# A change to a kernel

A Trainium2 kernel in Tile for eight cores. Each change is traced through the code before it is run; then its result is given, and at the end why.

## The inputs

From the reference program:

~~~python
D_MODEL = 1024
BATCH = 1
SEQ = 256
DEPTH = 1
DEC_BATCH = 1
DEC_SEQ = 512
PAST_LEN = 128
GRID_W = 64
MIX_WIDTH = D_MODEL
NA_HEADS = 8
NA_HEAD_DIM = 64
NA_WIDTH = NA_HEADS * NA_HEAD_DIM
NA_ROWS = 8
NA_COLS = 16
RET_HEADS = 4
RET_HEAD_DIM = 128
RET_WIDTH = RET_HEADS * RET_HEAD_DIM
RET_CHUNK = 128
ROPE_BASE = 10000.0
IN_COLS = 3 * NA_WIDTH + 4 * RET_WIDTH
PEER_HEADS = 8
PEER_QDIM = 256
PEER_HALF = PEER_QDIM // 2
N_KEYS = 128
N_EXPERTS = N_KEYS * N_KEYS
PEER_TOPK = 16
PEER_BLOCK = 128
EPS = 1e-6
kernel_name = 'hymba_na_retnet_peer_encoder'
_drawn_inputs = setup_float32
def setup_float32(seed: int = 0) -> dict:
    key = jax.random.key(0)
    ks = jax.random.split(key, 16)
    f32 = jnp.float32
    base = 1.0 - 2.0 ** (-5.0 - jnp.arange(RET_HEADS, dtype=f32))
    logit = jnp.log(base) - jnp.log1p(-base)
    return {
        'x_prompt': jax.random.normal(ks[0], (BATCH, SEQ, D_MODEL), f32),
        'x_sample': jax.random.normal(ks[1], (DEC_BATCH, DEC_SEQ, D_MODEL), f32),
        'norm1_g': 1.0 + 0.02 * jax.random.normal(ks[2], (DEPTH, D_MODEL), f32),
        'w_in': jax.random.normal(ks[3], (DEPTH, D_MODEL, IN_COLS), f32) * D_MODEL ** -0.5,
        'na_rpb': 0.1 * jax.random.normal(ks[4], (DEPTH, NA_HEADS, 2 * NA_ROWS - 1, 2 * NA_COLS - 1), f32),
        'ret_decay_fwd': logit[None, :] + 0.1 * jax.random.normal(ks[5], (DEPTH, RET_HEADS), f32),
        'ret_decay_bwd': logit[None, :] + 0.1 * jax.random.normal(ks[6], (DEPTH, RET_HEADS), f32),
        'ret_norm_g': 1.0 + 0.02 * jax.random.normal(ks[7], (DEPTH, RET_WIDTH), f32),
        'w_out': jax.random.normal(ks[8], (DEPTH, MIX_WIDTH, D_MODEL), f32) * MIX_WIDTH ** -0.5,
        'norm2_g': 1.0 + 0.02 * jax.random.normal(ks[9], (DEPTH, D_MODEL), f32),
        'peer_w_q': jax.random.normal(ks[10], (DEPTH, D_MODEL, PEER_HEADS * PEER_QDIM), f32) * D_MODEL ** -0.5,
        'peer_sub_keys': jax.random.normal(ks[11], (DEPTH, PEER_HEADS, 2, N_KEYS, PEER_HALF), f32) * PEER_HALF ** -0.5,
        'peer_u': jax.random.normal(ks[12], (DEPTH, N_EXPERTS, D_MODEL), f32) * D_MODEL ** -0.5,
        'peer_v': 0.5 * jax.random.normal(ks[13], (DEPTH, N_EXPERTS, D_MODEL), f32),
        'final_g': 1.0 + 0.02 * jax.random.normal(ks[14], (D_MODEL,), f32),
    }
def setup_float32(seed=0):
    import zlib
    import numpy as np
    out = dict(_drawn_inputs(seed))
    spreads = {}
    factors = {}
    for name, (base, spread) in spreads.items():
        noise = np.random.default_rng([zlib.crc32(name.encode()), seed]).standard_normal(out[name].shape)
        drawn = base * np.exp(spread * noise) if base else spread * noise
        out[name] = __import__('jax').numpy.asarray(drawn.astype(out[name].dtype))
    for name, factor in factors.items():
        out[name] = (out[name] * factor).astype(out[name].dtype)
    return out
def setup_inputs():
    return {k: jnp.asarray(v).astype(jnp.bfloat16) for k, v in setup_float32(0).items()}
~~~

## The kernel

This version passes the check below. Parts that the changes do not touch are left out, as marked.

~~~python
import math
import numpy as np
import concourse.bass as bass
from concourse import mybir
BF = mybir.dt.bfloat16
H = mybir.dt.float16
F32 = mybir.dt.float32
I16 = mybir.dt.int16
I32 = mybir.dt.int32
ACT = mybir.ActivationFunctionType
ALU = mybir.AluOpType
AX = mybir.AxisListType
GROUPS = [list(range(8))]
EPS = 1e-6
NEG = -30000.0
def input_shard_spec():
    chip = ("core_a", "core_b", "hbm")
    return {"peer_u": (None, chip, None), "peer_v": (None, chip, None)}
def _consts():
    inv = 1.0 / (10000.0 ** (np.arange(0, 128, 2, dtype=np.float64) / 128.0))
    pos = np.arange(512, dtype=np.float64)
    ang = np.concatenate([inv, inv])[:, None] * pos[None, :]
    cos = np.cos(ang)
    sin = np.sin(ang)
    sin[64:] *= -1.0
    rotq, diff = [], []
    p = np.arange(128)
    for par in range(2):
        qp = np.concatenate([32 * r + 16 * par + np.arange(16) for r in range(8)])
        qs = np.concatenate([64 * r + 32 * par + np.arange(32) for r in range(8)])
        idx = np.concatenate([qp, qs])
        rotq.append(np.concatenate([cos[:, idx], sin[:, idx]], axis=1))
        ms = np.arange(14) - 6
        ds = (64 * ms[:, None] + np.arange(32)[None, :] + 32 * par).reshape(-1)
        mp = np.arange(12) - 4
        dp = (32 * mp[:, None] + np.arange(16)[None, :] + 16 * par).reshape(-1)
        d = np.concatenate([ds, dp])[None, :] - p[:, None]
        diff.append(np.concatenate([np.maximum(d, 0), np.maximum(-d, 0)], axis=1))
    c = np.arange(64)
    cs = np.clip(c - 8, 0, 48)
    inside = (c[None, :] >= cs[:, None]) & (c[None, :] < cs[:, None] + 16)
    mask = np.where(inside, 0.0, NEG)
    mask = np.concatenate([mask, mask], axis=0)[::-1]
    main = np.concatenate(
        [np.eye(128), np.tile(np.arange(128.0)[None, :], (128, 1)), mask, np.eye(128)[::-1], cos, sin], axis=1
    )
    return (
        main.astype(np.float16),
        np.stack(rotq).astype(np.float16),
        np.stack(diff).astype(np.int16),
        np.tile(np.repeat(np.arange(128), 8).astype(np.float16)[None, :], (128, 1)),
    )
def kernel(tc, ins, outs):
    nc = tc.nc
    c_main, c_rotq, c_diff, c_iota8 = _consts()
    d_main = nc.inline_tensor(c_main, name="c_main")
    d_rotq = nc.inline_tensor(c_rotq, name="c_rotq")
    d_diff = nc.inline_tensor(c_diff, name="c_diff")
    d_iota8 = nc.inline_tensor(c_iota8, name="c_iota8")
    pid = nc.partition_id()
    head = pid // 2
    par = pid % 2
    xp, xs = ins["x_prompt"][0], ins["x_sample"][0]
    w_in = ins["w_in"][0].rearrange("(k p) c -> p k c", p=128)
    with (
        tc.sbuf_pool(name="keep", bufs=1) as keep,
        tc.psum_pool(name="psa", bufs=4) as psa,
        tc.psum_pool(name="psb", bufs=4) as psb,
    ):
        cm = keep.tile([128, 1472], H, name="cm")
        ident = cm[:, 0:128]
        flip = cm[:, 320:448]
        id32 = keep.tile([128, 128], F32, name="id32")
        iota32 = keep.tile([128, 128], I32, name="iota32")
        ut = keep.tile([128, 8, 2048], BF, name="ut", tag="ut")
        wq = keep.tile([128, 8, 2048], BF, name="wq", tag="wq")
        keysT = keep.tile([128, 2048], BF, name="keysT")
        fgb = keep.tile([96, 1024], BF, name="fgb")
        x2 = keep.tile([96, 1024], F32, name="x2")
        h2T = keep.tile([128, 8, 96], H, name="h2T")
        h2all = keep.tile([128, 8, 768], H, name="h2all", tag="h2all")
        cn = keep.tile([96, 1], F32, name="cn")
        mhalf = keep.tile([128, 8], F32, name="mhalf")
        nc.gpsimd.memset(mhalf[:], -0.5)
        def rsqrt(out, in_, n, scale):
            m = in_.shape[1]
            t = keep.tile([128, 8], F32, name="rs_t", tag="rs_t", bufs=4)
            nc.vector.tensor_scalar(t[0:n, 0:m], in_, scale, EPS, ALU.mult, ALU.add)
            nc.gpsimd.tensor_tensor(out, t[0:n, 0:m], mhalf[0:n, 0:m], ALU.pow)
        epst = keep.tile([128, 1], F32, name="epst")
        nc.gpsimd.memset(epst[:], EPS)
        def rsqrt_act(out, in_, p, scale):
            root = nc.scalar.activation(out, in_, ACT.Sqrt, scale=scale, bias=epst[p, :])
            nc.vector.reciprocal(out, out)
            return root
        def warm(rhs, lhsT, n):
            jp = psb.tile([128, 512], F32, name="jp", tag="b")
            for _ in range(n):
                nc.tensor.matmul(jp[0 : lhsT.shape[1], 0 : rhs.shape[1]], lhsT, rhs, start=True, stop=True)
        def after(ld, trig, why):
            tc.add_manual_dep(
                ld.ins,
                trig.ins.name,
                mybir.DependencyInfo(mybir.DependencyClass.Sync, mybir.DependencyReason.DATA),
                reason=why,
            )
        with tc.sbuf_pool(name="early", bufs=1) as ea:
            tab = ea.tile([128, 1], F32, name="tab")
            nc.scalar.activation(tab[:], epst[:], ACT.Sqrt)
            rp = ea.tile([16, 128], BF, name="rp")
            nc.vector.memset(rp[:], 0.0)
            nc.sync.dma_start(out=rp[1:16, 48:79], in_=ins["na_rpb"][0, bass.ds(pid, 1)].rearrange("a r c -> (a r) c"))
            xo = ea.tile([96, 1024], BF, name="xo")
            nc.scalar.dma_start(out=xo[32:96, :], in_=xs[bass.ds(pid * 64, 64), :])
            nc.sync.dma_start(out=xo[0:32, :], in_=xp[bass.ds(pid * 32, 32), :])
            g1b = ea.tile([96, 1024], BF, name="g1b")
            nc.sync.dma_start(out=g1b[:], in_=ins["norm1_g"][0:1, :].partition_broadcast(96))
            nc.sync.dma_start(out=cm[:, 0:448], in_=d_main[:, 0:448])
            dec = ea.tile([128, 2], BF, name="dec")
            nc.gpsimd.dma_start(out=dec[:, 0:1], in_=ins["ret_decay_fwd"][0:1, bass.ds(head, 1)].partition_broadcast(128))
            nc.gpsimd.dma_start(out=dec[:, 1:2], in_=ins["ret_decay_bwd"][0:1, bass.ds(head, 1)].partition_broadcast(128))
            ng = ea.tile([128, 1], BF, name="ng")
            nc.gpsimd.dma_start(out=ng[:], in_=ins["ret_norm_g"][0, bass.ds(head * 128, 128)].unsqueeze(1))
            d_rp = nc.dram_tensor("d_rp", [1, 16, 128], BF)
            nc.sync.dma_start(out=d_rp[0], in_=rp[:])
            w = ea.tile([128, 8, 704], BF, name="w")
            def load_na(s):
                return nc.sync.dma_start(out=w[:, :, 64 * s : 64 * s + 64], in_=w_in[:, :, bass.ds(512 * s + 64 * pid, 64)])
            def load_ret(j, s):
                return nc.sync.dma_start(
                    out=w[:, :, 192 + 128 * j : 320 + 128 * j],
                    in_=w_in[:, :, bass.ds(1536 + 512 * s + 128 * head, 128)],
                )
            load_na(0)
            load_na(1)
            load_ret(1, 1)
            t2 = ea.tile([128, 15, 64], BF, name="t2")
            rp_ap = d_rp[:, :, :]
            for half in range(2):
                nc.sync.dma_start(
                    out=t2[64 * half : 64 * half + 64, :, :],
                    in_=bass.AP(rp_ap.tensor, 128 * half, [[1, 64], [128, 15], [1, 64]]),
                )
            h1 = ea.tile([96, 1024], H, name="h1", tag="xh")
            h1T = ea.tile([128, 8, 96], H, name="h1T")
            hTs = [ea.tile([128, 8, 384], H, name=f"hT{hf}") for hf in range(2)]
            ssq = ea.tile([96, 2], F32, name="ssq")
            ssum = ea.tile([96, 1], F32, name="ssum")
            rstd = ea.tile([96, 1], F32, name="rstd")
            junk = ea.tile([96, 1024], BF, name="junk", tag="junk")
            xg = ea.tile([96, 1024], F32, name="xg", tag="pT512")
            nc.scalar.activation(junk[:, 0:512], xo[:, 0:512], ACT.Square, accum_out=ssq[:, 0:1])
            nc.vector.scalar_tensor_tensor(
                junk[:, 512:1024], xo[:, 512:1024], 1.0, xo[:, 512:1024], ALU.mult, ALU.mult, accum_out=ssq[:, 1:2]
            )
            nc.vector.tensor_tensor(ssum[:], ssq[:, 0:1], ssq[:, 1:2], ALU.add)
            rsqrt_act(rstd[:], ssum[:], slice(0, 96), 1.0 / 1024)
            for hf in range(2):
                hs = slice(hf * 512, (hf + 1) * 512)
                nc.vector.tensor_tensor(xg[:, hs], xo[:, hs], g1b[:, hs], ALU.mult)
            identb = ea.tile([96, 96], BF, name="identb")
            ones32 = ea.tile([96, 128], F32, name="ones32")
            onesb = ea.tile([128, 1], BF, name="onesb")
# ... lines 164 to 168 left out
            ptx = psb.tile([128, 8, 128], BF, name="ptx", tag="b")
            for k in range(8):
                nc.tensor.transpose(ptx[:, k, 0:96], xo[:, k * 128 : (k + 1) * 128], identb[:])
            for hf in range(2):
                pt = psb.tile([128, 8, 128], H, name="pt", tag="b")
                hs = slice(hf * 512, (hf + 1) * 512)
                nc.vector.tensor_scalar(h1[:, hs], xg[:, hs], rstd[:], None, ALU.mult)
                for k in range(4 * hf, 4 * hf + 4):
                    nc.tensor.transpose(pt[:, k, 0:96], h1[:, k * 128 : (k + 1) * 128], ident[0:96, 0:96])
                if hf == 0:
                    nc.scalar.copy(h1T[:, 0:4, :], pt[:, 0:4, 0:96])
                else:
                    h1_done = nc.vector.tensor_copy(h1T[:, 4:8, :], pt[:, 4:8, 0:96])
            xoT = ea.tile([128, 768], BF, name="xoT")
            s1 = ea.tile([96, 1], F32, name="s1")
            dg = ea.tile([96, 96], F32, name="dg")
            why = "behind the norm"
            after(nc.vector.tensor_copy(xoT[:].rearrange("p (k t) -> p k t", k=8), ptx[:, :, 0:96]), h1_done, why)
            after(nc.vector.tensor_scalar(s1[:], rstd[:], 1.0, None, ALU.min), h1_done, why)
            nc.vector.tensor_scalar(dg[:], id32[0:96, 0:96], s1[:], None, ALU.mult)
            warm(cm[:, 0:448], h1T[:, 3, :], 8)
            with tc.collective(replica_groups=GROUPS, shared_outs=[t[:] for t in hTs], sems=2) as cc:
                incs = [
# ... lines 192 to 199 left out
                for hf in range(2):
                    cc.wait_inc(cc.sems[hf], incs[hf], acquire=[hTs[hf][:]])
                trig0 = cc.last_trigger
            h4s = [t[:].rearrange("p r (k t) -> p r k t", k=4) for t in hTs]
            why = "loads behind the gather of the rows"
            after(nc.sync.dma_start(out=cm[:, 448:1472], in_=d_main[:, 448:1472]), h1_done, why)
            after(load_ret(2, 0), h1_done, why)
            rotq = ea.tile([128, 768], H, name="rotq")
            after(nc.sync.dma_start(out=rotq[:], in_=d_rotq[bass.ds(par, 1)].rearrange("a p c -> (a p) c")), h1_done, why)
            after(load_ret(3, 3), h1_done, why)
            diff = ea.tile([128, 1280], I16, name="diff")
            after(nc.sync.dma_start(out=diff[:], in_=d_diff[bass.ds(par, 1)].rearrange("a p c -> (a p) c")), h1_done, why)
            after(load_na(2), h1_done, why)
            after(load_ret(0, 2), h1_done, why)
            t2m = ea.tile([128, 15, 64], H, name="t2m")
            nc.vector.tensor_tensor(t2m[:], t2[:], cm[:, 256:320].unsqueeze(1).broadcast_to([128, 15, 64]), ALU.add)
            keys_rows = ins["peer_sub_keys"][0].rearrange("h s n c -> (h s n) c")
            after(nc.sync.dma_start_transpose(out=keysT[:].unsqueeze(1), in_=keys_rows), trig0, why)
            after(nc.sync.dma_start_transpose(out=ut[:, :, 0:256], in_=ins["peer_u"][0, 0:256, :]), trig0, why)
            wo = ea.tile([128, 8, 1024], BF, name="wo")
            wo_src = ins["w_out"][0].rearrange("(k p) d -> p k d", p=128)
            for k in range(2):
                after(nc.sync.dma_start(out=wo[:, 4 * k : 4 * k + 4, :], in_=wo_src[:, 4 * k : 4 * k + 4, :]), trig0, why)
            g2T = ea.tile([128, 8], BF, name="g2T")
            after(nc.sync.dma_start(out=g2T[:], in_=ins["norm2_g"][0].rearrange("(k p) -> p k", p=128)), trig0, why)
            wq_src = ins["peer_w_q"][0].rearrange("(k p) c -> p k c", p=128)
            def load_wq(c, trig):
                after(
                    nc.sync.dma_start(out=wq[:, :, c * 256 : (c + 1) * 256], in_=wq_src[:, :, c * 256 : (c + 1) * 256]),
                    trig,
                    "weights of the queries",
                )
            for c in range(3):
                load_wq(c, trig0)
            nd = ea.tile([128, 2], F32, name="nd")
            ab = ea.tile([128, 2], F32, name="ab")
            lg = ea.tile([128, 2], F32, name="lg")
            after(nc.vector.tensor_scalar(nd[:], dec[:], -1.0, None, ALU.mult), h1_done, "decays behind the norm")
            nc.vector.tensor_tensor(ab[:], nd[:], dec[:], ALU.max)
            nc.scalar.activation(ab[:], ab[:], ACT.Exp, scale=-1.0)
            nc.scalar.activation(ab[:], ab[:], ACT.Ln, bias=1.0)
            nc.scalar.activation(tab[:], ab[:, 0:1], ACT.Tanh)
            nc.vector.tensor_scalar(nd[:], dec[:], 0.0, None, ALU.min)
            nc.vector.tensor_tensor(lg[:], nd[:], ab[:], ALU.subtract)
            lsc = ea.tile([128, 1], F32, name="lsc")
            nc.vector.memset(lsc[:], -0.5 * math.log(128.0))
            ngh = ea.tile([128, 1], F32, name="ngh")
            after(nc.vector.tensor_scalar(ngh[:], ng[:], 0.5, None, ALU.mult), h1_done, "gain behind the norm")
            dmat = ea.tile([128, 640], H, name="dmat")
            dback = ea.tile([128, 640], H, name="dback")
            blocks = ((0, 256), (256, 512))
            def rows_of(k, t0):
                h = h4s[k // 4]
                return h[:, :, k % 4, 0:32] if t0 == 0 else h[:, :, k % 4, 32:96]
            hqp = ea.tile([128, 8, 8, 16], H, name="hqp")
            hqs = ea.tile([128, 8, 8, 32], H, name="hqs")
            hN = ea.tile([128, 8, 768], H, name="hN", tag="hN")
            for hf in range(2):
                ks = slice(4 * hf, 4 * hf + 4)
                h4 = h4s[hf]
                nc.vector.tensor_copy(hN[:, ks, 256:768].rearrange("p k (r t) -> p r k t", r=8), h4[:, :, :, 32:96])
                nc.gpsimd.tensor_copy(hN[:, ks, 0:256].rearrange("p k (r t) -> p r k t", r=8), h4[:, :, :, 0:32])
                nc.gpsimd.tensor_copy(hqp[:, ks], h4[:, :, :, bass.ds(par * 16, 16)].rearrange("p r k t -> p k r t"))
                nc.gpsimd.tensor_copy(hqs[:, ks], h4[:, :, :, bass.ds(par * 32 + 32, 32)].rearrange("p r k t -> p k r t"))
            send1 = ea.tile([128, 8, 144], H, name="send1")
            recv1 = ea.tile([128, 8, 144], H, name="recv1")
            nc.gpsimd.memset(send1[64:128, :, 0:96], 0.0)
            qT = ea.tile([64, 768], H, name="qT")
            kT = ea.tile([64, 768], H, name="kT")
            rkT = ea.tile([128, 768], H, name="rkT")
            rqT = ea.tile([128, 384], H, name="rqT")
            sg = ea.tile([128, 384], F32, name="sg")
            v = ea.tile([128, 6, 192], H, name="v")
            pTs = [ea.tile([128, tn // 128, tn], H, name="pT", tag=f"pT{tn}") for _, tn in blocks]
            sts = [ea.tile([128, 2, 128], H, name="st0"), ea.tile([128, 4, 256], H, name="st1")]
            mv = ea.tile([128, 3, 2], F32, name="mv")
            rr = ea.tile([128, 3], F32, name="rr")
            def bank():
                return psb.tile([128, 512], F32, name="psj", tag="b")
            def project(ps, c0, t0, tn, hf):
                for k in range(4 * hf, 4 * hf + 4):
                    mm = nc.tensor.matmul(ps[:, 0:tn], w[:, k, c0 : c0 + 128], rows_of(k, t0), start=k == 0, stop=k == 7)
                return mm
            def split_qk(ps, t0, tn):
                nc.scalar.mul(qT[:, t0 : t0 + tn], ps[0:64, 0:tn], 0.125)
                nc.vector.tensor_copy(kT[:, t0 : t0 + tn], ps[64:128, 0:tn])
            def rotate(out, ps, n, cos, sin):
                t0_ = ea.tile([128, 512], H, name="t0", tag="t0", bufs=2)
                t1 = ea.tile([128, 512], H, name="t1", tag="t1", bufs=2)
                t3 = ea.tile([128, 512], H, name="t3", tag="t3", bufs=2)
                nc.scalar.copy(t0_[:, 0:n], ps[:, 0:n])
                nc.vector.tensor_tensor(t3[0:64, 0:n], t0_[64:128, 0:n], sin[64:128], ALU.mult)
                nc.vector.tensor_tensor(t3[64:128, 0:n], t0_[0:64, 0:n], sin[0:64], ALU.mult)
                nc.vector.tensor_tensor(t1[:, 0:n], t0_[:, 0:n], cos, ALU.mult)
                return nc.vector.tensor_tensor(out, t1[:, 0:n], t3[:, 0:n], ALU.add)
            def rotate_rk(ps, t0, tn):
                rotate(rkT[:, t0 : t0 + tn], ps, tn, cm[:, 448 : 448 + tn], cm[:, 960 : 960 + tn])
            def project_q(ps, c0):
                for q, o, n in ((hqp, 0, 128), (hqs, 128, 256)):
                    for k in range(8):
                        nc.tensor.matmul(ps[:, o : o + n], w[:, k, c0 : c0 + 128], q[:, k, :, :], start=k == 0, stop=k == 7)
            def project_v(n):
                ps = bank()
                for k in range(8):
                    nc.tensor.matmul(ps[:, 0:192], hN[:, k, n * 128 : (n + 1) * 128], w[:, k, 128:320], start=k == 0, stop=k == 7)
                return nc.scalar.copy(v[:, n, :], ps[:, 0:192])
            def na_scores(t0, tn, a):
                rows = tn // 64
                s_ps = psa.tile([128, 512], F32, name="s_ps", tag="a")
                s0 = 7 - 2 * a
                bias = nc.tensor.matmul(s_ps[:, 0:tn], flip, t2m[:, s0 : s0 + rows, :].rearrange("p r c -> p (r c)"), start=True, stop=False)
                after(bias, half_done, "bias behind the first half")
                nc.tensor.matmul(s_ps[:, 0:tn], qT[:, t0 + a * 128 : t0 + (a + 1) * 128], kT[:, t0 : t0 + tn], start=False, stop=True)
                nm = ea.tile([128, 1], F32, name="nm", tag="nm", bufs=4)
                sm = ea.tile([128, 1], F32, name="sm", tag="sm", bufs=6)
                mx = nc.vector.tensor_reduce(nm[:], s_ps[:, 0:tn], AX.X, ALU.max, negate=True)
                pr = ea.tile([128, tn], H, name="pr", tag=f"pr{tn}", bufs=tn // 128)
                ex = nc.scalar.activation(pr[:, 0:tn], s_ps[:, 0:tn], ACT.Exp, bias=nm[:], accum_out=sm[:])
                return pr, sm, ex, mx
            def na_scale(tn, pr, sm, *_):
                nc.vector.reciprocal(sm[:], sm[:])
                return nc.vector.tensor_scalar(pr[:, 0:tn], pr[:, 0:tn], sm[:], None, ALU.mult)
            def na_probs(t0, tn, a, pr, sm, *_):
                nt = tn // 128
                pt = psb.tile([128, 8, 128], H, name="pt", tag="b")
                for kt in range(nt):
                    nc.tensor.transpose(pt[:, kt, :], pr[:, kt * 128 : (kt + 1) * 128], ident)
                (nc.vector.tensor_copy if t0 == 0 else nc.scalar.copy)(pTs[t0 // 256][:, 0:nt, a * 128 : (a + 1) * 128], pt[:, 0:nt, :])
            def na_out(t0, tn):
                nt = tn // 128
                o_ps = psa.tile([128, 512], F32, name="o_ps", tag="a")
                for kt in range(nt):
                    mm = nc.tensor.matmul(
                        o_ps[0:64, 0:tn], v[:, t0 // 128 + kt, 0:64], pTs[t0 // 256][:, kt, 0:tn], start=kt == 0, stop=kt == nt - 1
                    )
                c0 = 0 if t0 == 0 else 32
                nc.scalar.copy(send1[0:64, :, c0 : c0 + tn // 8], o_ps[0:64, 0:tn].rearrange("p (r i) -> p r i", r=8))
                return mm
            def ret_scores(t0, kt):
                q0, qn = (0, 128) if t0 == 0 else (128, 256)
                s_ps = psa.tile([128, 512], F32, name="s_ps", tag="a")
                nc.tensor.matmul(s_ps[:, 0:qn], rkT[:, t0 + kt * 128 : t0 + (kt + 1) * 128], rqT[:, q0 : q0 + qn], start=True, stop=True)
                off = 448 + 16 * (4 - 4 * kt) if t0 == 0 else 32 * (6 - 2 * kt)
                st = nc.vector.tensor_tensor(sts[t0 // 256][:, kt, 0:qn], s_ps[:, 0:qn], dmat[:, off : off + qn], ALU.mult)
                after(st, scaled, "decays behind the probabilities")
            def ret_out(t0):
                nk, nj, j0 = (2, 1, 0) if t0 == 0 else (4, 2, 1)
                st = sts[t0 // 256]
                o_ps = psa.tile([128, 512], F32, name="o_ps", tag="a")
# ... lines 349 to 357 left out
                for j in range(nj):
                    bs = ea.tile([128, 6], F32, name="bs", tag="bs", bufs=3)
# ... lines 360 to 362 left out
            def ret_norm(op, os_, rpt):
                rsqrt(rr[:], mv[:, :, 1], 128, 1.0)
                ocs = []
                for j, o in enumerate((op[:, 0:128], os_[:, 0:128], os_[:, 128:256])):
                    oc = ea.tile([128, 128], BF, name="oc", tag="oc", bufs=3)
                    nc.vector.tensor_scalar(oc[:], o, mv[:, j, 0:1], None, ALU.subtract)
                    ocs.append(oc)
                for j in range(3):
                    rd = ea.tile([128, 128], H, name="rd", tag="rd", bufs=3)
# ... lines 372 to 378 left out
            def ret_send(o, n, f0, f1, rpt):
                return nc.vector.scalar_tensor_tensor(
                    send1[:, :, f0:f1],
                    rpt[:, o : o + n].rearrange("p (r i) -> p r i", r=8),
                    ngh[:],
                    sg[:, o : o + n].rearrange("p (r i) -> p r i", r=8),
                    ALU.mult,
                    ALU.mult,
                )
# ... lines 388 to 399 left out
            rotate_rk(rkp, p0, pn)
            sp = [na_scores(s0_, sn, a) for a in range(2)]
            project(rks, 320, s0_, sn, 1)
            rotate_rk(rks, s0_, sn)
            sp += [na_scores(s0_, sn, a) for a in range(2, 4)]
            why = "decays behind the scores"
            after(nc.scalar.activation(dmat[:], diff[:, 0:640], ACT.Exp, bias=lsc[:], scale=lg[:, 0:1]), sp[1][2], why)
            after(nc.scalar.activation(dback[:], diff[:, 640:1280], ACT.Exp, scale=lg[:, 1:2]), sp[2][2], why)
            after(nc.vector.tensor_tensor(dmat[:], dmat[:], dback[:], ALU.mult), sp[3][3], why)
            ps = bank()
            project_q(ps, 448)
            rotate(rqT[:], ps, 384, rotq[:, 0:384], rotq[:, 384:768])
            for x in pp:
                na_scale(pn, *x)
            for x in sp:
                scaled = na_scale(sn, *x)
            ps = bank()
            project_q(ps, 576)
            nc.scalar.activation(sg[:], ps[:, 0:384], ACT.Tanh, scale=0.5)
            nc.vector.scalar_tensor_tensor(sg[:], sg[:], 1.0, ps[:, 0:384], ALU.add, ALU.mult)
            project_v(0)
            project_v(1)
# ... lines 422 to 427 left out
            with tc.collective(replica_groups=GROUPS, shared_outs=[recv1[:]], sems=1) as cc:
# ... lines 429 to 436 left out
                rpt = psb.tile([128, 512], F32, name="rpt", tag="b")
                on = ret_norm(op, os_, rpt)
                ret_send(0, 128, 96, 112, rpt)
                psx = psa.tile([128, 512], F32, name="psx", tag="a")
                nc.tensor.matmul(psx[:, 0:96], ones32[:], dg[:], start=True, stop=True)
                sent = ret_send(128, 256, 112, 144, rpt)
                big = ea.tile([128, 3072], F32, name="big", tag="hN")
# ... lines 444 to 462 left out
            mix = ea.tile([128, 8, 96], H, name="mix")
# ... lines 464 to 469 left out
            rs = ea.tile([96, 1], F32, name="rs")
            cd = ea.tile([96, 96], F32, name="cd")
            with tc.collective(replica_groups=GROUPS, shared_outs=[h2all[:]], sems=2) as cc:
                for d0, dn in ((0, 3), (3, 3), (6, 2)):
                    hs = slice(d0 * 96, (d0 + dn) * 96)
                    ps = psa.tile([128, 512], F32, name="ps", tag="a")
                    for j in range(dn):
                        d = d0 + j
                        for k in range(8):
                            mixed = nc.tensor.matmul(
                                ps[:, j * 96 : j * 96 + 96], wo[:, k, d * 128 : (d + 1) * 128], mix[:, k, :], start=k == 0, stop=k == 7
                            )
                    nc.vector.tensor_tensor(x2T[:, hs], ps[:, 0 : dn * 96], xoT[:, hs], ALU.add)
                    nc.vector.tensor_tensor(x2s[:, hs], x2T[:, hs], gs_[:, hs], ALU.mult)
                    nc.scalar.activation(sq[:, hs], x2T[:, hs], ACT.Square)
                def queries(ps, c, ks):
                    for k in ks:
                        mm = nc.tensor.matmul(
                            ps[:, c % 4, 0:96], wq[:, k, c * 128 : (c + 1) * 128], x2s[:, k * 96 : k * 96 + 96], start=k == 0, stop=k == 7
                        )
                        after(mm, mixed, "behind the output projection")
                    return mm
                psq = [psb.tile([128, 4, 128], F32, name="psq", tag="b") for _ in range(2)]
                for q in range(2):
                    queries(psq[q], 4 * q, range(6))
                pm = psa.tile([128, 512], F32, name="pm", tag="a")
                xts = []
                for hf in range(2):
                    xts.append(psb.tile([128, 512], F32, name="xt", tag="b"))
                    for j in range(4 - 2 * hf):
                        o = hf * 384 + j * 96
                        nc.tensor.transpose(xts[hf][0:96, j * 128 : j * 128 + 128], x2T[:, o : o + 96], id32[:])
                for k in range(8):
                    nc.tensor.matmul(pm[0:96, 0:1], sq[:, k * 96 : k * 96 + 96], onesb[:], start=k == 0, stop=k == 7)
                for j in range(2, 4):
                    o = 384 + j * 96
                    nc.tensor.transpose(xts[1][0:96, j * 128 : j * 128 + 128], x2T[:, o : o + 96], id32[:])
                nc.scalar.activation(rs[:], pm[0:96, 0:1], ACT.Sqrt, scale=1.0 / 1024, bias=epst[0:96, :])
                nc.vector.tensor_tensor(rs[:], rs[:], s1[:], ALU.mult)
                nc.vector.reciprocal(cn[:], rs[:])
                nc.vector.tensor_scalar(cd[:], id32[0:96, 0:96], cn[:], None, ALU.mult)
                pc = psa.tile([128, 512], F32, name="pc", tag="a")
                nc.tensor.matmul(pc[:, 0:96], ones32[:], cd[:], start=True, stop=True)
                for hf in range(2):
                    nc.scalar.copy(x2[:, hf * 512 : hf * 512 + 512], xts[hf][0:96, :])
                for hf in range(2):
                    nc.vector.tensor_tensor(
                        h2T[:, 4 * hf : 4 * hf + 4, :],
                        x2s[:, hf * 384 : hf * 384 + 384].rearrange("p (k t) -> p k t", k=4),
                        pc[:, 0:96].unsqueeze(1).broadcast_to([128, 4, 96]),
                        ALU.mult,
                    )
                cols = [slice(hf * 384, hf * 384 + 384) for hf in range(2)]
                incs = [
                    cc.remote_dma_broadcast_einops(
# ... lines 525 to 534 left out
        with tc.sbuf_pool(name="late", bufs=1, reuse_waits="tile") as la:
            vt = la.tile([128, 16, 1024], BF, name="vt")
# ... lines 537 to 544 left out
            iota8 = la.tile([128, 128, 8], H, name="iota8", tag="iota8")
# ... lines 546 to 549 left out
            qh = la.tile([128, 16, 96], H, name="qh", tag="qh")
            sc = la.tile([96, 16, 128], F32, name="sc", tag="sc")
            for q in range(2):
                queries(psq[q], 4 * q, range(6, 8))
            for q4 in range(4):
                ps = psq[q4] if q4 < 2 else psb.tile([128, 4, 128], F32, name="psq", tag="b")
# ... lines 556 to 559 left out
            for q4 in range(4):
                ps = psb.tile([128, 4, 128], F32, name="psq", tag="b")
# ... lines 562 to 573 left out
            act = la.tile([128, 2, 16, 384], BF, name="act")
            todo = [(b, i) for i in range(16) for b in range(2)]
            def first_product(n):
                ge = None
                for _ in range(min(n, len(todo))):
                    b, i = todo.pop(0)
                    ps = psa.tile([128, 512], F32, name="ps", tag="a")
# ... lines 581 to 594 left out
            top = la.tile([96, 16, 16], F32, name="top")
# ... lines 596 to 599 left out
            ti = la.tile([96, 8, 2, 16], I32, name="ti")
# ... lines 601 to 605 left out
            cand = la.tile([96, 8, 54], F32, name="cand")
            cidx = la.tile([96, 8, 54], I32, name="cidx")
# ... lines 608 to 624 left out
            mx = la.tile([96, 8], F32, name="mx")
# ... lines 626 to 630 left out
            best = la.tile([96, 8, 16], F32, name="best")
# ... lines 632 to 635 left out
            ent = la.tile([96, 3, 128], F32, name="ent", tag="ent")
            bi = la.tile([96, 2, 128], I32, name="bi")
# ... lines 638 to 642 left out
            den = la.tile([96, 8, 16], F32, name="den")
# ... lines 644 to 648 left out
            z = la.tile([96, 8], F32, name="z")
# ... lines 650 to 653 left out
            pe = psb.tile([128, 3, 128], F32, name="pe", tag="b")
            for j in range(3):
                nc.tensor.transpose(pe[:, j, 0:96], ent[:, j, :], id32[0:96, 0:96])
            entT = la.tile([128, 3, 96], H, name="entT")
            nc.vector.tensor_copy(entT[:], pe[:, :, 0:96])
            gs = keep.tile([128, 2, 8, 768], H, name="gs", tag="wq")
            gall = la.tile([128, 2, 8, 768], H, name="gall", tag="gall")
            for b in range(2):
                for t8 in range(6):
                    oh = la.tile([128, 2, 128, 8], H, name="oh", tag="oh", bufs=3)
# ... lines 664 to 669 left out
                    for half in range(2):
                        pg = psb.tile([128, 4, 128], F32, name="pg", tag="b")
# ... lines 672 to 686 left out
            osum = la.tile([48, 1024], BF, name="osum", tag="ent")
            x3g = la.tile([48, 1024], F32, name="x3g", tag="sc")
            sq3 = la.tile([48, 1024], BF, name="sq3", tag="qh")
            fin = la.tile([48, 1024], BF, name="fin", tag="iota8")
            fall = la.tile([48, 8, 1024], BF, name="fall", tag="gall")
            last = keep.tile([80, 3, 1024], F32, name="last", tag="h2all")
            osl = la.tile([80, 1024], BF, name="osl", tag="cidx")
            fall2 = keep.tile([80, 8, 1024], BF, name="fall2", tag="ut")
# ... lines 695 to 697 left out
            late = la.tile([128, 1], F32, name="late")
            nc.scalar.activation(late[:], act[:, 1, 15, 0:1], ACT.Sqrt, scale=0.0, bias=epst[:])
            def norm_half(g, p, hf, x2_, os_, x3g_, sq_, ssq_):
                hs = slice(hf * 512, (hf + 1) * 512)
                nc.vector.tensor_tensor(x2_[p, hs], x2_[p, hs], os_[p, hs], ALU.add)
                if g:
                    nc.scalar.activation(sq_[p, hs], x2_[p, hs], ACT.Square, accum_out=ssq_[p, hf : hf + 1])
                else:
                    nc.vector.scalar_tensor_tensor(
                        sq_[p, hs], x2_[p, hs], 1.0, x2_[p, hs], ALU.mult, ALU.mult, accum_out=ssq_[p, hf : hf + 1]
                    )
                nc.vector.tensor_tensor(x3g_[p, hs], x2_[p, hs], fgb[p, hs], ALU.mult)
            def norm_end(g, p, x3g_, fin_, ssq_):
                rstd3 = la.tile([96, 1], F32, name="rstd3", tag="rstd3", bufs=4)
                nc.vector.tensor_tensor(ssq_[p, 0:1], ssq_[p, 0:1], ssq_[p, 1:2], ALU.add)
                root = rsqrt_act(rstd3[p, :], ssq_[p, 0:1], p, 1.0 / 1024)
                c = 640 if g == 5 else 1024
                nc.vector.tensor_scalar(fin_[p, 0:c], x3g_[p, 0:c], rstd3[p, :], None, ALU.mult)
                if c < 1024:
                    nc.scalar.mul(fin_[p, c:1024], x3g_[p, c:1024], rstd3[p, :])
                return root
# ... lines 719 to 734 left out
            ssqs = [la.tile([96, 2], F32, name="ssq3", tag="ssq3", bufs=4) for _ in range(4)]
            pl = [slice(32 * g, 32 * g + 16) for g in range(3)]
            def second_product(t, hf, y):
                b, m = divmod(t, 3)
                hs = slice(hf * 512, (hf + 1) * 512)
                ps = psa.tile([128, 512], F32, name="ps", tag="a")
                for i in range(16):
                    nc.tensor.matmul(ps[:], act[:, b, i, m * 128 : (m + 1) * 128], vt[:, i, hs], start=i == 0, stop=i == 15)
                return nc.scalar.copy(y[:, hs], ps[:])
            def reduce_of(t, y, c0=0, c1=1024):
                dst = osum[16 * t : 16 * t + 16, :] if t < 3 else osl[pl[t - 3], c0:c1]
                return dst, y[:, c0:c1], True
            def single(t, hf):
                norm_half(t, pl[t - 3], hf, last[:, 0, :], osl, last[:, 1, :], sql, ssqs[t - 2])
            def single_end(t):
                return norm_end(t, pl[t - 3], last[:, 1, :], finl, ssqs[t - 2])
            def gather_of(t):
                return fall2[pl[t - 3]], finl[pl[t - 3]], False
            ys = [None] * 6
            for t in range(6):
                ys[t] = la.tile([128, 1024], BF, name="y", tag="oh", bufs=3)
# ... lines 756 to 795 left out
~~~

## The check

Each version is built for the chip and then run in the instruction-level simulator with its race detector on. The run must end, and the outputs must be finite and agree with the reference within bounds. A version can fail by a data race, a semaphore race, a deadlock, NaN or inf, wrong values, a read of memory that it has not written, or a refusal by the build. The simulator fills memory that was never written with NaN and refuses most reads of bytes that still belong to an earlier tile. Tile gives a tile its slot at its first write; tiles of one tag take their slots in the order in which the code first writes them, while other ready work may be reordered; a deadlock over slots is found when the kernel is built.

## Change 1, to the kernel above

~~~diff
--- before.py
+++ after.py
@@ -23,19 +23,14 @@
     cos = np.cos(ang)
     sin = np.sin(ang)
     sin[64:] *= -1.0
-    rotq, diff = [], []
+    diff = []
     p = np.arange(128)
     for par in range(2):
-        qp = np.concatenate([32 * r + 16 * par + np.arange(16) for r in range(8)])
-        qs = np.concatenate([64 * r + 32 * par + np.arange(32) for r in range(8)])
-        idx = np.concatenate([qp, qs])
-        rotq.append(np.concatenate([cos[:, idx], sin[:, idx]], axis=1))
         ms = np.arange(14) - 6
         ds = (64 * ms[:, None] + np.arange(32)[None, :] + 32 * par).reshape(-1)
         mp = np.arange(12) - 4
         dp = (32 * mp[:, None] + np.arange(16)[None, :] + 16 * par).reshape(-1)
-        d = np.concatenate([ds, dp])[None, :] - p[:, None]
-        diff.append(np.concatenate([np.maximum(d, 0), np.maximum(-d, 0)], axis=1))
+        diff.append(np.concatenate([ds, dp])[None, :] - p[:, None])
     c = np.arange(64)
     cs = np.clip(c - 8, 0, 48)
     inside = (c[None, :] >= cs[:, None]) & (c[None, :] < cs[:, None] + 16)
@@ -46,15 +41,13 @@
     )
     return (
         main.astype(np.float16),
-        np.stack(rotq).astype(np.float16),
         np.stack(diff).astype(np.int16),
         np.tile(np.repeat(np.arange(128), 8).astype(np.float16)[None, :], (128, 1)),
     )
 def kernel(tc, ins, outs):
     nc = tc.nc
-    c_main, c_rotq, c_diff, c_iota8 = _consts()
+    c_main, c_diff, c_iota8 = _consts()
     d_main = nc.inline_tensor(c_main, name="c_main")
-    d_rotq = nc.inline_tensor(c_rotq, name="c_rotq")
     d_diff = nc.inline_tensor(c_diff, name="c_diff")
     d_iota8 = nc.inline_tensor(c_iota8, name="c_iota8")
     pid = nc.partition_id()
@@ -109,12 +102,12 @@
             nc.scalar.activation(tab[:], epst[:], ACT.Sqrt)
             rp = ea.tile([16, 128], BF, name="rp")
             nc.vector.memset(rp[:], 0.0)
-            nc.sync.dma_start(out=rp[1:16, 48:79], in_=ins["na_rpb"][0, bass.ds(pid, 1)].rearrange("a r c -> (a r) c"))
             xo = ea.tile([96, 1024], BF, name="xo")
             nc.scalar.dma_start(out=xo[32:96, :], in_=xs[bass.ds(pid * 64, 64), :])
             nc.sync.dma_start(out=xo[0:32, :], in_=xp[bass.ds(pid * 32, 32), :])
             g1b = ea.tile([96, 1024], BF, name="g1b")
-            nc.sync.dma_start(out=g1b[:], in_=ins["norm1_g"][0:1, :].partition_broadcast(96))
+            nc.scalar.dma_start(out=g1b[:], in_=ins["norm1_g"][0:1, :].partition_broadcast(96))
+            nc.sync.dma_start(out=rp[1:16, 48:79], in_=ins["na_rpb"][0, bass.ds(pid, 1)].rearrange("a r c -> (a r) c"))
             nc.sync.dma_start(out=cm[:, 0:448], in_=d_main[:, 0:448])
             dec = ea.tile([128, 2], BF, name="dec")
             nc.gpsimd.dma_start(out=dec[:, 0:1], in_=ins["ret_decay_fwd"][0:1, bass.ds(head, 1)].partition_broadcast(128))
@@ -134,13 +127,11 @@
             load_na(0)
             load_na(1)
             load_ret(1, 1)
-            t2 = ea.tile([128, 15, 64], BF, name="t2")
+            g2r = ea.tile([8, 128], BF, name="g2r")
+            nc.sync.dma_start(out=g2r[:], in_=ins["norm2_g"][0].rearrange("(k p) -> k p", p=128))
+            t2 = ea.tile([64, 16, 64], BF, name="t2")
             rp_ap = d_rp[:, :, :]
-            for half in range(2):
-                nc.sync.dma_start(
-                    out=t2[64 * half : 64 * half + 64, :, :],
-                    in_=bass.AP(rp_ap.tensor, 128 * half, [[1, 64], [128, 15], [1, 64]]),
-                )
+            nc.sync.dma_start(out=t2[:], in_=bass.AP(rp_ap.tensor, 0, [[1, 64], [128, 16], [1, 64]]))
             h1 = ea.tile([96, 1024], H, name="h1", tag="xh")
             h1T = ea.tile([128, 8, 96], H, name="h1T")
             hTs = [ea.tile([128, 8, 384], H, name=f"hT{hf}") for hf in range(2)]
@@ -184,6 +175,10 @@
             dg = ea.tile([96, 96], F32, name="dg")
             why = "behind the norm"
             after(nc.vector.tensor_copy(xoT[:].rearrange("p (k t) -> p k t", k=8), ptx[:, :, 0:96]), h1_done, why)
+            g2T = ea.tile([128, 8], BF, name="g2T")
+            ptg = psa.tile([128, 1024], BF, name="ptg", tag="a")
+            nc.tensor.transpose(ptg[:, 0:8], g2r[:], identb[0:8, 0:8])
+            after(nc.vector.tensor_copy(g2T[:], ptg[:, 0:8]), h1_done, why)
             after(nc.vector.tensor_scalar(s1[:], rstd[:], 1.0, None, ALU.min), h1_done, why)
             nc.vector.tensor_scalar(dg[:], id32[0:96, 0:96], s1[:], None, ALU.mult)
             warm(cm[:, 0:448], h1T[:, 3, :], 8)
@@ -204,15 +199,19 @@
             why = "loads behind the gather of the rows"
             after(nc.sync.dma_start(out=cm[:, 448:1472], in_=d_main[:, 448:1472]), h1_done, why)
             after(load_ret(2, 0), h1_done, why)
-            rotq = ea.tile([128, 768], H, name="rotq")
-            after(nc.sync.dma_start(out=rotq[:], in_=d_rotq[bass.ds(par, 1)].rearrange("a p c -> (a p) c")), h1_done, why)
             after(load_ret(3, 3), h1_done, why)
-            diff = ea.tile([128, 1280], I16, name="diff")
+            diff = ea.tile([128, 640], I16, name="diff")
             after(nc.sync.dma_start(out=diff[:], in_=d_diff[bass.ds(par, 1)].rearrange("a p c -> (a p) c")), h1_done, why)
             after(load_na(2), h1_done, why)
             after(load_ret(0, 2), h1_done, why)
             t2m = ea.tile([128, 15, 64], H, name="t2m")
-            nc.vector.tensor_tensor(t2m[:], t2[:], cm[:, 256:320].unsqueeze(1).broadcast_to([128, 15, 64]), ALU.add)
+            for half in range(2):
+                nc.vector.tensor_tensor(
+                    t2m[64 * half : 64 * half + 64],
+                    t2[:, half : half + 15, :],
+                    cm[0:64, 256:320].unsqueeze(1).broadcast_to([64, 15, 64]),
+                    ALU.add,
+                )
             keys_rows = ins["peer_sub_keys"][0].rearrange("h s n c -> (h s n) c")
             after(nc.sync.dma_start_transpose(out=keysT[:].unsqueeze(1), in_=keys_rows), trig0, why)
             after(nc.sync.dma_start_transpose(out=ut[:, :, 0:256], in_=ins["peer_u"][0, 0:256, :]), trig0, why)
@@ -220,8 +219,6 @@
             wo_src = ins["w_out"][0].rearrange("(k p) d -> p k d", p=128)
             for k in range(2):
                 after(nc.sync.dma_start(out=wo[:, 4 * k : 4 * k + 4, :], in_=wo_src[:, 4 * k : 4 * k + 4, :]), trig0, why)
-            g2T = ea.tile([128, 8], BF, name="g2T")
-            after(nc.sync.dma_start(out=g2T[:], in_=ins["norm2_g"][0].rearrange("(k p) -> p k", p=128)), trig0, why)
             wq_src = ins["peer_w_q"][0].rearrange("(k p) c -> p k c", p=128)
             def load_wq(c, trig):
                 after(
@@ -241,6 +238,8 @@
             nc.scalar.activation(tab[:], ab[:, 0:1], ACT.Tanh)
             nc.vector.tensor_scalar(nd[:], dec[:], 0.0, None, ALU.min)
             nc.vector.tensor_tensor(lg[:], nd[:], ab[:], ALU.subtract)
+            lgn = ea.tile([128, 1], F32, name="lgn")
+            nc.vector.tensor_scalar(lgn[:], lg[:, 1:2], -1.0, None, ALU.mult)
             lsc = ea.tile([128, 1], F32, name="lsc")
             nc.vector.memset(lsc[:], -0.5 * math.log(128.0))
             ngh = ea.tile([128, 1], F32, name="ngh")
@@ -283,17 +282,19 @@
             def split_qk(ps, t0, tn):
                 nc.scalar.mul(qT[:, t0 : t0 + tn], ps[0:64, 0:tn], 0.125)
                 nc.vector.tensor_copy(kT[:, t0 : t0 + tn], ps[64:128, 0:tn])
-            def rotate(out, ps, n, cos, sin):
+            def rotate(out, ps, n, pieces):
                 t0_ = ea.tile([128, 512], H, name="t0", tag="t0", bufs=2)
                 t1 = ea.tile([128, 512], H, name="t1", tag="t1", bufs=2)
                 t3 = ea.tile([128, 512], H, name="t3", tag="t3", bufs=2)
                 nc.scalar.copy(t0_[:, 0:n], ps[:, 0:n])
-                nc.vector.tensor_tensor(t3[0:64, 0:n], t0_[64:128, 0:n], sin[64:128], ALU.mult)
-                nc.vector.tensor_tensor(t3[64:128, 0:n], t0_[0:64, 0:n], sin[0:64], ALU.mult)
-                nc.vector.tensor_tensor(t1[:, 0:n], t0_[:, 0:n], cos, ALU.mult)
+                for cs, split, cos, sin in pieces:
+                    a, b, c = split(t0_[:, cs]), split(t1[:, cs]), split(t3[:, cs])
+                    nc.vector.tensor_tensor(c[0:64], a[64:128], sin[64:128], ALU.mult)
+                    nc.vector.tensor_tensor(c[64:128], a[0:64], sin[0:64], ALU.mult)
+                    nc.vector.tensor_tensor(b, a, cos, ALU.mult)
                 return nc.vector.tensor_tensor(out, t1[:, 0:n], t3[:, 0:n], ALU.add)
             def rotate_rk(ps, t0, tn):
-                rotate(rkT[:, t0 : t0 + tn], ps, tn, cm[:, 448 : 448 + tn], cm[:, 960 : 960 + tn])
+                rotate(rkT[:, t0 : t0 + tn], ps, tn, ((slice(0, tn), lambda x: x, cm[:, 448 : 448 + tn], cm[:, 960 : 960 + tn]),))
             def project_q(ps, c0):
                 for q, o, n in ((hqp, 0, 128), (hqs, 128, 256)):
                     for k in range(8):
@@ -403,12 +404,18 @@
             rotate_rk(rks, s0_, sn)
             sp += [na_scores(s0_, sn, a) for a in range(2, 4)]
             why = "decays behind the scores"
-            after(nc.scalar.activation(dmat[:], diff[:, 0:640], ACT.Exp, bias=lsc[:], scale=lg[:, 0:1]), sp[1][2], why)
-            after(nc.scalar.activation(dback[:], diff[:, 640:1280], ACT.Exp, scale=lg[:, 1:2]), sp[2][2], why)
-            after(nc.vector.tensor_tensor(dmat[:], dmat[:], dback[:], ALU.mult), sp[3][3], why)
+            after(nc.scalar.activation(dmat[:], diff[:], ACT.Exp, bias=lsc[:], scale=lg[:, 0:1]), sp[1][2], why)
+            after(nc.scalar.activation(dback[:], diff[:], ACT.Exp, bias=lsc[:], scale=lgn[:]), sp[2][2], why)
+            after(nc.vector.tensor_tensor(dmat[:], dmat[:], dback[:], ALU.min), sp[3][3], why)
             ps = bank()
             project_q(ps, 448)
-            rotate(rqT[:], ps, 384, rotq[:, 0:384], rotq[:, 384:768])
+            pieces = []
+            for o, n in ((0, 16), (128, 32)):
+                cs_, sn_ = (
+                    cm[:, c : c + 16 * n].rearrange("p (r t) -> p r t", r=8)[:, :, bass.ds(par * n, n)] for c in (448, 960)
+                )
+                pieces.append((slice(o, o + 8 * n), lambda x: x.rearrange("p (r t) -> p r t", r=8), cs_, sn_))
+            rotate(rqT[:], ps, 384, pieces)
             for x in pp:
                 na_scale(pn, *x)
             for x in sp:
@@ -491,27 +498,34 @@
                     return mm
                 psq = [psb.tile([128, 4, 128], F32, name="psq", tag="b") for _ in range(2)]
                 for q in range(2):
-                    queries(psq[q], 4 * q, range(6))
+                    firstq = queries(psq[q], 4 * q, range(6))
                 pm = psa.tile([128, 512], F32, name="pm", tag="a")
+                def mean_square(ks):
+                    for k in ks:
+                        mm = nc.tensor.matmul(pm[0:96, 0:1], sq[:, k * 96 : k * 96 + 96], onesb[:], start=k == 0, stop=k == 7)
+                    return mm
+                def rows_back(hf):
+                    xts.append(psb.tile([128, 512], F32, name="xt", tag="b"))
+                    for j in range(4):
+                        o = hf * 384 + j * 96
+                        mm = nc.tensor.transpose(xts[hf][0:96, j * 128 : j * 128 + 128], x2T[:, o : o + 96], id32[:])
+                        after(mm, firstq, why)
+                    return mm
                 xts = []
-                for hf in range(2):
-                    xts.append(psb.tile([128, 512], F32, name="xt", tag="b"))
-                    for j in range(4 - 2 * hf):
-                        o = hf * 384 + j * 96
-                        nc.tensor.transpose(xts[hf][0:96, j * 128 : j * 128 + 128], x2T[:, o : o + 96], id32[:])
-                for k in range(8):
-                    nc.tensor.matmul(pm[0:96, 0:1], sq[:, k * 96 : k * 96 + 96], onesb[:], start=k == 0, stop=k == 7)
-                for j in range(2, 4):
-                    o = 384 + j * 96
-                    nc.tensor.transpose(xts[1][0:96, j * 128 : j * 128 + 128], x2T[:, o : o + 96], id32[:])
-                nc.scalar.activation(rs[:], pm[0:96, 0:1], ACT.Sqrt, scale=1.0 / 1024, bias=epst[0:96, :])
+                why = "behind the norm"
+                mean_square(range(6))
+                mm = rows_back(0)
+                after(mean_square(range(6, 7)), mm, why)
+                summed = mean_square(range(7, 8))
+                after(rows_back(1), summed, why)
+                root = nc.scalar.activation(rs[:], pm[0:96, 0:1], ACT.Sqrt, scale=1.0 / 1024, bias=epst[0:96, :])
                 nc.vector.tensor_tensor(rs[:], rs[:], s1[:], ALU.mult)
                 nc.vector.reciprocal(cn[:], rs[:])
                 nc.vector.tensor_scalar(cd[:], id32[0:96, 0:96], cn[:], None, ALU.mult)
                 pc = psa.tile([128, 512], F32, name="pc", tag="a")
                 nc.tensor.matmul(pc[:, 0:96], ones32[:], cd[:], start=True, stop=True)
                 for hf in range(2):
-                    nc.scalar.copy(x2[:, hf * 512 : hf * 512 + 512], xts[hf][0:96, :])
+                    after(nc.scalar.copy(x2[:, hf * 512 : hf * 512 + 512], xts[hf][0:96, :]), root, why)
                 for hf in range(2):
                     nc.vector.tensor_tensor(
                         h2T[:, 4 * hf : 4 * hf + 4, :],
~~~

### Trace

1. Hunks in order.
 - `_consts`: `rotq` is gone. `diff` becomes one signed array of 640 columns per parity.
 - Loads: `rp` moves later on sync, and `g1b` moves to the scalar queue. New `g2r` [8,128]. `t2` is [64,16,64] from one DMA.
 - `g2T` now comes from a transpose into `ptg` (psa, tag "a") and a vector copy.
 - `t2m` is built by two half-partition adds. The `rotq` load is removed, and `diff` is [128,640].
 - New `lgn` [128,1].
 - `rotate` takes pieces. `dmat` and `dback` use the signed `diff`, then `ALU.min`.
 - The query rotation slices `cm` by `par`.
 - The `pm`, `xt` and `x2` instructions get a new order and new edges.

2. Bias table. Does the single DMA stay inside `d_rp`? Its last index is 63 + 15*128 + 63 = 2046, and 2048 elements exist. Old partition 64h+p, row r, column c held flat element 128h+p+128r+c. The new `t2[:, half : half + 15, :]` gives p+128(h+r)+c, which is the same. For h=1 the rows are 1..15, inside 16.

3. The mask now comes from `cm[0:64]` for both halves. After `[::-1]`, row i holds mask[63-i] for i<64, and row 64+i also holds mask[63-i]. The values agree. Both SBUF inputs start at partition 0, so the Vector hang described in the Trainium skill's VectorE page does not arise. An output at partition 64 from inputs at 0 is a 64-lane shift, the same kind as `t3[64:128]` from `t0_[0:64]`.

4. `rp` and `g1b`. The memset of `rp` precedes its DMA, which still stands above the `d_rp` store in code. Both go through tracked tiles, so the store waits for the row load. `g1b` is a tracked tile, and the `xg` product waits for its load. The change of queue removes no wait.

5. `g2T`. `norm2_g` as `(k p) -> k p` gives g2r[k,p] = g[128k+p]. The transpose yields ptg[p,k], which equals the old `(k p) -> p k`. `identb[0:8,0:8]` is a corner of the identity used just above by the `ptx` transposes. The output is bf16, unit step, count 8 (even) and aligned, so the word-pair rule for 2-byte transposes in the PSUM page holds. The tile is 2048 bytes, one bank. Only columns 0:8 are read. Could the slot stall? `ptg` is released by a copy behind `h1_done`, and `h1_done` needs `pt` in psb, not tag "a". There is no cycle. Every printed reader of `g2T` lies in a left-out block after this write.

6. Space: `t2` gains 128 bytes, `g2r` takes 256 and `lgn` is small. `rotq` frees 1536 and `diff` frees 1280. Use shrinks.

7. Query rotation. Piece (0,16): `cm[:, 448:704]` viewed as 8 rows of 32, taken at par*16 for 16, gives positions 32r+16par+i, the old `qp`. Piece (128,32): `cm[:, 448:960]` as 8 rows of 64 at par*32 gives 64r+32par+i, the old `qs`. Sine at 960 goes to 1216 and to 1472, the end of `cm`. The output slices are 0:128 and 128:384, which cover 384. `sin[64:128]` pairs with `a[64:128]`, and 0:64 with 0:64, so the start quadrants match. The generator is consumed at once, so `n` is not stale. The `par` offset on vector is a register-held free-dimension offset, as in the gpsimd copies of `h4`, at fp16 alignment. For `rotate_rk` the identity split reproduces the old three products. `cm[:, 448:1472]` is loaded under the same name beforehand.

8. Decays, algebra. With lf, lb negative, the old product is exp(lsc + lf·max(d,0) + lb·max(-d,0)). New first factor: exp(lsc + lf·d). New second: exp(lsc - lb·d). For d>0 the first is below exp(lsc) and the second above. For d<0 the order flips. At d=0 both equal exp(lsc). `ALU.min` therefore selects the old value, and `bias=lsc` on both is right. `lgn` is written from `lg[:, 1:2]` before its use.

9. Decays, range. The unselected branch grows. How large is it? `ms` runs -6..7, so for par 0 the smallest d is 64*(-6) + 0 - 127 = -511. For par 1 the largest is 64*7 + 31 + 32 - 0 = 511. Head 0 (cores 0 and 1) has base 1 - 1/32 = 0.96875, so |lf| is near 0.0317. lsc = -0.5·ln 128 = -2.426. The exponent at d=-511 is 0.0317*511 - 2.426 = 13.8, and exp(13.8) is about 9.8e5.

10. `dmat` and `dback` are declared `ea.tile([128, 640], H, ...)`, and H is float16 with largest finite value 65504, whose logarithm is 11.09. The write overflows where |lf|·|d| exceeds 13.52. At 0.0317 that is |d| above about 426, well inside the table. Do the drawn logits prevent it? The threshold at 511 is |lf| > 0.02645, that is a logit below about 3.62. The unperturbed logit is ln 31 = 3.434 and the added term is 0.1 times a normal draw. A draw above about 1.85 would be needed to escape, and in both directions to keep both tables finite. Head 1 gives 0.01575*511 - 2.43 = 5.6, finite, and heads 2 and 3 are smaller.

11. Does the infinity reach an output? The `min` with the other factor, at most exp(lsc) = 0.088, gives a finite value. There is no inf times zero and no inf minus inf, so `dmat` is finite before `ret_scores`. The final numbers would agree. The infinity does stand in the fp16 result of the activation, however, which an inf check "on the way" meets. The old `max(d,0)` split kept every exponent at or below zero and had none. The Trainium skill does not say whether a float16 write saturates.

12. Norm block. `psq` takes two "b" slots and the two `xt` tiles the other two, as before. The new edges run transposes after `firstq`, `pm` k=6 after the first `xt`, the last transpose of the second `xt` after `summed`, and the copies after `root`. `root` needs `pm` only, and `pm` never waits on an `xt` copy or on a slot those copies free. No cycle forms. `pm` has its own bank, so transposes between its k=5 and k=6 matmuls cannot clear its written-bits. k=0 starts and k=7 stops, with all eight covered once. `xts = []` and `why` are set before the first call. All eight transposes are written before `x2` reads them.

13. Weighing. Tables, gain, rotation, slots and edges close. What remains is step 10: on cores 0 and 1 the discarded exponential branch exceeds float16 and becomes inf in `dmat` or `dback`, on every schedule. If intermediate results are held to be finite, that write is the first failure. If only outputs are examined, the `min` removes it and the version passes. The forecast is an infinity on the way, with a pass as the close alternative.

Verdict before the run: it produces NaN or inf (chance of passing: 42 in 100).

### Result

The version produced NaN or inf.

~~~text
concourse.bass_interp.WorkerFailure: Worker process crashed during simulation: 1 (exit code 1), 2 (exit code 1)
Worker 1 raised bass_rust.NonfiniteError: dmat_260 has 1328 nonfinite elements, 1.6210937500000002%
(The other workers' errors are in this exception's `raised`, and on stderr.)
~~~

## Trying a fix

Step 10 found it: the discarded branch exceeds 65504 in float16. The 1328 elements of `dmat_260` are 1.62% of 128*640; `dback` has the same slip. A repair must bound both: halve every exponent, take `ALU.min`, then square, which needs no wider tile.

~~~diff
--- before.py
+++ after.py
@@ -239,8 +239,9 @@
             nc.vector.tensor_scalar(nd[:], dec[:], 0.0, None, ALU.min)
             nc.vector.tensor_tensor(lg[:], nd[:], ab[:], ALU.subtract)
-            lgn = ea.tile([128, 1], F32, name="lgn")
-            nc.vector.tensor_scalar(lgn[:], lg[:, 1:2], -1.0, None, ALU.mult)
+            lgn = ea.tile([128, 2], F32, name="lgn")
+            nc.vector.tensor_scalar(lgn[:, 0:1], lg[:, 0:1], 0.5, None, ALU.mult)
+            nc.vector.tensor_scalar(lgn[:, 1:2], lg[:, 1:2], -0.5, None, ALU.mult)
             lsc = ea.tile([128, 1], F32, name="lsc")
-            nc.vector.memset(lsc[:], -0.5 * math.log(128.0))
+            nc.vector.memset(lsc[:], -0.25 * math.log(128.0))
             ngh = ea.tile([128, 1], F32, name="ngh")
             after(nc.vector.tensor_scalar(ngh[:], ng[:], 0.5, None, ALU.mult), h1_done, "gain behind the norm")
@@ -405,7 +406,8 @@
             sp += [na_scores(s0_, sn, a) for a in range(2, 4)]
             why = "decays behind the scores"
-            after(nc.scalar.activation(dmat[:], diff[:], ACT.Exp, bias=lsc[:], scale=lg[:, 0:1]), sp[1][2], why)
-            after(nc.scalar.activation(dback[:], diff[:], ACT.Exp, bias=lsc[:], scale=lgn[:]), sp[2][2], why)
+            after(nc.scalar.activation(dmat[:], diff[:], ACT.Exp, bias=lsc[:], scale=lgn[:, 0:1]), sp[1][2], why)
+            after(nc.scalar.activation(dback[:], diff[:], ACT.Exp, bias=lsc[:], scale=lgn[:, 1:2]), sp[2][2], why)
             after(nc.vector.tensor_tensor(dmat[:], dmat[:], dback[:], ALU.min), sp[3][3], why)
+            nc.vector.tensor_tensor(dmat[:], dmat[:], dmat[:], ALU.mult)
             ps = bank()
             project_q(ps, 448)
~~~

With `lsc` halved, the largest exponent near 13.8 becomes about 6.9, so both tables stay near 1000. Squaring the minimum, at most about 0.3, restores the old decay with comparable float16 rounding. `lgn` grows by 4 bytes per partition. The remaining risks are a left-out reader of `lsc`, which is unlikely, and a second fault in the reordered norm block or the sliced rotation that this message hid. Chance of passing: 83 in 100.

The patched version passed the check.

The run confirms that halved exponents keep both tables finite and that the squared minimum agrees with the reference within bounds. It was not run on a chip. The patch cures the fault, at the price of two more Vector multiplies, one over the 640 columns of `dmat` and one over a single column of `lgn`. The message names only `dmat_260`; that `dback` overflowed too was inferred from the algebra and the size of the drawn decays. Its headroom is finite: at |d| = 511 float16 holds up to |lg| near 0.048. That no left-out line reads `lsc` was a guess. The other hunks were not tested alone.

## Why change 1 failed

The rule comes from the message: the simulator can reject a tile that holds nonfinite elements, even an intermediate one whose infinities `ALU.min` would discard. Before the change the `np.maximum` split kept every exponent at or below zero, so no value that the two activations wrote could exceed 1. On a chip `ALU.min` against the other factor, at most 0.088 there, would replace each infinity before `dmat` is used (not run).

The trace in hindsight. The forecast was right, and by the real cause. The deciding steps 9 and 10 hold, with the exponent of 13.8 and the escape draw of about 1.85. The result settles the doubts left in steps 11 and 13: the float16 write was not saturated in the simulator, and an intermediate infinity counts even though `min` discards it. The pass of the patched version shows no second fault behind the first. Step 5's readers of `g2T` rest on left-out lines. Worker 2's error is not shown.

To carry over. When a selection by minimum replaces clamped exponents, evaluate the discarded branch at the extreme table index and compare it with the storage type's largest finite value; halving the exponents and squaring the minimum avoids the overflow where half the exponent fits.
